# A change to a kernel

A Trainium2 kernel in Tile. Each change is traced through the code before it is run; then its result is given, and at the end why.

## The inputs

From the reference program:

~~~python
D_MODEL = 2048
BATCH = 1
SEQ = 256
DEPTH = 4
CHUNK = 64
Q_BLOCK = 128
N_MIXERS = 3
N_A = (DEPTH + 2) // 3
N_B = (DEPTH + 1) // 3
N_C = DEPTH // 3
PLE_DIM = 256
ROPE_THETA = 10000.0
EPS = 1e-6
DA_HEAD_DIM = 128
DA_V_DIM = 2 * DA_HEAD_DIM
DA_HEADS = D_MODEL // DA_V_DIM
DA_WIDTH = DA_HEADS * DA_V_DIM
MLA_NOPE = 128
MLA_ROPE = 64
MLA_V = 128
MLA_HEADS = D_MODEL // MLA_V
MLA_Q_RANK = 512
MLA_KV_RANK = 512
MLA_WIDTH = MLA_HEADS * MLA_V
LRU_WIDTH = D_MODEL
LRU_BLOCKS = 8
LRU_BLOCK = LRU_WIDTH // LRU_BLOCKS
CONV_WIDTH = 4
LRU_C = 8.0
F32 = jnp.float32
DEPTH_2 = 2
N_A_LAYERS = DEPTH_2 // 2
N_B_LAYERS = DEPTH_2 - N_A_LAYERS
SSD_EXPAND = 2
SSD_D_INNER = SSD_EXPAND * D_MODEL
SSD_HEAD_DIM = 64
SSD_N_HEADS = SSD_D_INNER // SSD_HEAD_DIM
SSD_N_GROUPS = 8
SSD_HEADS_PER_GROUP = SSD_N_HEADS // SSD_N_GROUPS
SSD_D_STATE = 128
SSD_CONV_W = 4
SSD_CHUNK = 256
SSD_BC_DIM = SSD_N_GROUPS * SSD_D_STATE
SSD_CONV_DIM = SSD_D_INNER + 2 * SSD_BC_DIM
def setup_inputs(seed=0):
    out = dict(first_inputs(seed))
    for name, value in second_inputs(seed + 1).items():
        if name != "x":
            out[name + "_2"] = value
    return out
def setup_inputs(seed=0):
    import zlib
    import numpy as np
    out = dict(_drawn_inputs(seed))
    spreads = {}
    factors = {'a_lambda_k1': 5.25,
     'a_lambda_q2': 3.025,
     'b_cq_norm': 8.0,
     'b_ckv_norm': 8.0,
     'b_q_nope_norm': 8.0,
     'b_q_rope_norm': 8.0,
     'b_k_nope_norm': 8.0,
     'b_k_rope_norm': 8.0,
     'c_b_a': 41.33,
     'c_b_x': 8.0,
     'ple_norm': 3.669,
     'ada_b_2': 8.0,
     'ln_g_2': 3.936,
     'ln_b_2': 4.018,
     'a_conv_b_2': 8.0,
     'a_D_2': 64.0,
     'a_norm_g_2': 26.151}
    for name, (base, spread) in spreads.items():
        noise = np.random.default_rng([zlib.crc32(name.encode()), seed]).standard_normal(out[name].shape)
        drawn = base * np.exp(spread * noise) if base else spread * noise
        out[name] = __import__('jax').numpy.asarray(drawn.astype(out[name].dtype))
    for name, factor in factors.items():
        out[name] = (out[name] * factor).astype(out[name].dtype)
    return out
~~~

## The kernel

This version passes the check below. Parts that the changes do not touch are left out, as marked.

~~~python
import math
from contextlib import ExitStack
import numpy as np
import concourse.bass as bass
import concourse.tile as tile
from concourse import mybir
from concourse.masks import make_identity
F32 = mybir.dt.float32
F32R = mybir.dt.float32r
I32 = mybir.dt.int32
BF16 = mybir.dt.bfloat16
AF = mybir.ActivationFunctionType
ALU = mybir.AluOpType
AX = mybir.AxisListType
P = 128
T = 256
D = 2048
EPS = 1e-6
EPS2 = 1e-5
ALPHA = 4.0 ** 0.25
BIG = 1e30
TWO_PI = 2.0 * math.pi
MAGIC = 12582912.0
WARM = 16
URGENT = 1000
_VEC_SPEC = [
# ... lines 27 to 32 left out
_VOFF = {}
_NV = 0
# ... lines 35 to 37 left out
_ROW_SPEC = [
# ... lines 39 to 41 left out
_ROFF = {}
_NR = 0
# ... lines 44 to 46 left out
_WEIGHTS = {
# ... lines 48 to 66 left out
def _cuts(name):
    return _WEIGHTS[name]
# ... lines 69 to 75 left out
        for k0 in range(0, kts, s):
# ... lines 77 to 83 left out
def _slopes():
    n = 24
    s = 2.0 ** (-8.0 * np.arange(1, n + 1) / n)
    return s.reshape(3, 8).astype(np.float32)
# ... lines 88 to 103 left out
    def f(a):
        return np.asarray(a)
    def cols(a):
        return f(a).reshape(-1, P).T
    vec = np.zeros((P, _NV), np.float32)
# ... lines 109 to 136 left out
    def __init__(self, gen, wait):
        self.gen, self.wait, self.done = gen, wait, False
    def step(self):
        try:
            self.wait = next(self.gen)
        except StopIteration:
            self.done = True
class Weight:
    def __init__(self, ap, name):
        self.ap, (self.kts, self.widths, self.step) = ap, _cuts(name)
    def part(self, n0, n, k0, k1):
        step = self.step or max(1, 2048 // n)
        c0 = k0 // step * step
        c1 = min(self.kts, c0 + step)
        assert k1 <= c1
        o = self.kts * P * n0 + c0 * P * n
        v = self.ap[o:o + (c1 - c0) * P * n].rearrange("(p k n) -> p k n", p=P, n=n)
        return v[:, k0 - c0:k1 - c0, :]
class Build:
    def __init__(self, ctx, tc, I, out):
        self.tc, self.nc, self.I, self.out = tc, tc.nc, I, out
        E = ctx.enter_context
        self.cp = E(tc.tile_pool(name="cp", bufs=1))
        self.sp = E(tc.tile_pool(name="sp", bufs=19))
        self.xp = E(tc.tile_pool(name="xp", bufs=4))
        self.wp = E(tc.tile_pool(name="wp", bufs=3))
        self.hp = E(tc.tile_pool(name="hp", bufs=3))
        self.tp = E(tc.tile_pool(name="tp", bufs=6))
        self.mp = E(tc.tile_pool(name="mp", bufs=4))
        self.rp = E(tc.tile_pool(name="rp", bufs=1))
        self.pa = E(tc.tile_pool(name="pa", bufs=2, space=bass.MemoryType.PSUM))
        self.pb = E(tc.tile_pool(name="pb", bufs=4, space=bass.MemoryType.PSUM))
        self.dp = E(tc.tile_pool(name="dp", bufs=1, space=bass.MemoryType.DRAM))
        self.phase = ExitStack()
        self.ap_ = self.phase.enter_context(tc.tile_pool(name="ada", bufs=1))
        self.jobs = []
        self.early = []
        self.late = False
        self.bg = []
# ... lines 176 to 179 left out
    def W(self, name, layer=0):
        return Weight(self.I[name][layer], name)
    def slot(self, dt=F32):
        return self.sp.tile([P, 4, T], dt, name="s", tag="s")
    def duo(self, x=False):
        if x:
            p = self.xp.tile([P, 4, 2, T], F32R, name="x", tag="x")
            return p[:, :, 0, :], p[:, :, 1, :], p
        return self.slot(F32R), self.slot(F32R)
    def tmp(self, n=512):
        t = self.tp.tile([P, 512], F32, name="t", tag="t")
        return t[:, :n]
    def small(self, shape):
        n = int(np.prod(shape[1:]))
        t = self.mp.tile([P, 16], F32, name="m", tag="m", bufs=32)
        v = t[:shape[0], :n]
        if len(shape) == 3:
            v = v.rearrange("p (a b) -> p a b", a=shape[1])
        return v
    def ps(self):
        return self.pb.tile([P, 512], F32, name="ps", tag="ps")
    def vec(self, name, i=0, n=1):
        o = _VOFF[name] + i
        return self.vecs[:, o:o + n]
    def row_load(self, dst, name, i, n, eng=None):
        o = _ROFF[name] + i
        (eng or self.nc.scalar).dma_start(out=dst, in_=self.I["row"][:, o:o + n].to_broadcast([P, n]))
    def go(self, gen, wait=0):
        j = Job(gen, wait)
        if wait <= 0:
            j.step()
        if not j.done:
            self.jobs.append(j)
        return j
    def ktick(self):
        for j in list(self.jobs):
            if j.done:
                continue
            j.wait -= 1
            if j.wait <= 0:
                j.step()
        self.jobs = [j for j in self.jobs if not j.done]
    def finish(self, *jobs):
        todo = [j for j in jobs if not j.done]
        while todo:
            for j in todo:
                j.step()
            todo = [j for j in todo if not j.done]
        self.jobs = [j for j in self.jobs if not j.done]
    def chunk_tick(self):
        self.bg_acc += self.bg_rate
        while self.bg and self.bg_acc >= 1.0:
            self.bg_acc -= 1.0
            self.bg.pop(0)()
    def load(self, src, kt, n):
        w = self.wp.tile([P, 4, 512], F32, name="w", tag="w")
        v = w[:, :, :].rearrange("p a b -> p (a b)")[:, :kt * n].rearrange("p (a b) -> p a b", a=kt)
        self.nc.sync.dma_start(out=v, in_=src)
        return v
    def split(self, w, kt, n):
        nc = self.nc
        parts = []
        half = max(1, min(kt, 1024 // n))
        for k0 in range(0, kt, half):
            k1 = min(kt, k0 + half)
            m = (k1 - k0) * n
            src = w[:, k0:k1, :].rearrange("p a b -> p (a b)")
            hi = self.hp.tile([P, 1024], F32R, name="hi", tag="hi")
            nc.scalar.activation(hi[:, :m], src, AF.Copy)
            lo = self.hp.tile([P, 1024], F32R, name="lo", tag="lo")
            nc.vector.tensor_tensor(out=lo[:, :m], in0=src, in1=hi[:, :m].bitcast(F32), op=ALU.subtract)
            for k in range(k1 - k0):
                parts.append((hi[:, k * n:(k + 1) * n], lo[:, k * n:(k + 1) * n]))
        return parts
    def chunks(self, W, kts, n0, n, merged=False):
        step = max(1, 2048 // n)
        cuts = list(range(0, kts, step)) + [kts]
        if len(self.early) == 4:
            cuts.insert(1, step // 2)
        for k0, k1 in zip(cuts[:-1], cuts[1:]):
            src = W.part(n0, n, k0, k1)
            with self.tc.high_priority(offset=self.ahead):
                if self.early:
                    self.early.pop(0)()
                w = self.load(src, k1 - k0, n)
                parts = self.split(w, k1 - k0, n)
            for k in range(k0, k1):
                yield k, parts[k - k0]
                if not merged or k % 2:
                    self.ktick()
            self.chunk_tick()
    def matB(self, W, kts, n0, n, x, outs):
        nt = (n + P - 1) // P
        for k, (hi, lo) in self.chunks(W, kts, n0, n):
            xh, xl = x(k)
            for i in range(nt):
                c0, c1 = i * P, min(n, (i + 1) * P)
                o, first, last = outs[i]
                for p, (a, b) in enumerate(((hi, xh), (hi, xl), (lo, xh))):
                    self.nc.tensor.matmul(
                        out=o, lhsT=a[:, c0:c1], rhs=b,
                        start=(k == 0 and p == 0 and first), stop=(k == kts - 1 and p == 2 and last))
    def accB(self):
        a = self.pa.tile([P, 2, 512], F32, name="acc", tag="acc")
        outs = [(a[:, i // 2, T * (i % 2):T * (i % 2) + T], i % 2 == 0, i % 2 == 1) for i in range(4)]
        return a, outs
    def groupB(self, W, kts, n0, x):
        a, outs = self.accB()
        self.matB(W, kts, n0, 512, x, outs)
        return a
    def matM(self, W, kts, n0, x):
        a = self.pa.tile([P, 2, 512], F32, name="acc", tag="acc")
        for k, (hi, lo) in self.chunks(W, kts, n0, 256, True):
            xh, _ = x(k)
            xx = x.pair(k)
            for i in range(2):
                c = slice(i * P, (i + 1) * P)
                self.nc.tensor.matmul(out=a[:, i, :], lhsT=hi[:, c], rhs=xx, start=(k == 0), stop=False)
                self.nc.tensor.matmul(out=a[:, i, :T], lhsT=lo[:, c], rhs=xh, start=False, stop=(k == kts - 1))
        return a
    def join(self, a, out):
        u = self.tmp().rearrange("p (a t) -> p a t", a=2)
        self.nc.scalar.activation(u, a[:, :, T:], AF.Copy)
        self.nc.vector.tensor_tensor(out=out, in0=a[:, :, :T], in1=u, op=ALU.add)
    def halves(self, W, kts, n0, x, out):
        for b in range(2):
            v = out[:, 2 * b:2 * b + 2, :]
            self.join(self.matM(W, kts, n0 + 256 * b, x), v)
            yield b, v
    def matA(self, W, kts, n0, n, x, outs=None):
        a = None
        if outs is None:
            a = self.pa.tile([P, 2, 512], F32, name="acc", tag="acc")
            outs = [a[:, t, :] for t in range(2)]
        for k, (hi, lo) in self.chunks(W, kts, n0, n):
            xh, xl = x(k)
            for t in range(2):
                s = slice(t * P, (t + 1) * P)
                for p, (b, w) in enumerate(((xh, hi), (xl, hi), (xh, lo))):
                    self.nc.tensor.matmul(
                        out=outs[t][:, :n], lhsT=b[:, s], rhs=w,
                        start=(k == 0 and p == 0), stop=(k == kts - 1 and p == 2))
        return a
    @staticmethod
    def xsel(slots, make=None):
        def f(k):
            j = k // 4
            if slots[j] is None:
                slots[j] = make(j)
            return slots[j][0][:, k % 4, :], slots[j][1][:, k % 4, :]
        f.pair = lambda k: slots[k // 4][2][:, k % 4].rearrange("p a t -> p (a t)")
        return f
    @staticmethod
    def four(a):
        return a.rearrange("p b (a t) -> p (b a) t", a=2)
    @staticmethod
    def flat(s):
        return s.rearrange("p a b -> p (a b)")
    def hilo(self, src, x=False):
        nc = self.nc
        d = self.duo(x)
        hi, lo = d[:2]
        nc.scalar.activation(hi, src, AF.Copy)
        nc.vector.tensor_tensor(out=lo, in0=src, in1=hi.bitcast(F32), op=ALU.subtract)
        return d
    def hilo_scaled(self, src, gcol, x=False):
        nc = self.nc
        d = self.duo(x)
        hi, lo = d[:2]
        for i in range(4):
            nc.scalar.activation(hi[:, i, :], src[:, i, :], AF.Copy, scale=gcol(i))
            nc.vector.scalar_tensor_tensor(
                out=lo[:, i, :], in0=src[:, i, :], scalar=gcol(i), in1=hi[:, i, :].bitcast(F32),
                op0=ALU.mult, op1=ALU.subtract)
        return d
    def sumsq_add(self, acc, src):
        nc = self.nc
        sq = self.slot()
        nc.scalar.activation(sq, src, AF.Square)
        f = self.flat(sq)
        if acc is None:
            acc = self.rp.tile([P, 512], F32, name="ssacc", tag="ssacc", bufs=3)
            nc.gpsimd.tensor_tensor(out=acc, in0=f[:, :512], in1=f[:, 512:], op=ALU.add)
        else:
            nc.gpsimd.tensor_tensor(out=acc, in0=acc, in1=f[:, :512], op=ALU.add)
            nc.gpsimd.tensor_tensor(out=acc, in0=acc, in1=f[:, 512:], op=ALU.add)
        return acc
    def colsum(self, out, acc):
        nc = self.nc
        ps = self.ps()
        for b in range(4):
            nc.tensor.transpose(ps[:, b * P:(b + 1) * P], acc[:, b * P:(b + 1) * P], self.ident)
        nc.vector.tensor_reduce(
            out=out, in_=ps.rearrange("p (h t f) -> p t h f", h=2, t=2), axis=AX.XY, op=ALU.add)
    def rpow(self, out, in_):
        n = 1
        for d in in_.shape[1:]:
            n *= d
        h = self.mhalf[:in_.shape[0], :n]
        if len(in_.shape) == 3:
            h = h.rearrange("p (a b) -> p a b", a=in_.shape[1])
        self.nc.gpsimd.tensor_tensor(out=out, in0=in_, in1=h, op=ALU.pow)
    def rms_r(self, acc, dim, eps):
        m = self.small([P, 2])
        if len(acc.shape) == 3:
            q = self.small([P, 2, 2])
            self.nc.gpsimd.tensor_tensor(out=q, in0=acc[:, 0:2, :], in1=acc[:, 2:4, :], op=ALU.add)
            self.nc.gpsimd.tensor_tensor(out=m, in0=q[:, 0, :], in1=q[:, 1, :], op=ALU.add)
        else:
            self.colsum(m, acc)
        self.nc.gpsimd.tensor_scalar(out=m, in0=m, scalar1=1.0 / dim, scalar2=eps, op0=ALU.mult, op1=ALU.add)
        r = self.rp.tile([P, 2], F32, name="r", tag="r", bufs=6)
        self.rpow(r, m)
        return r
    def bcast_tok(self, r, ps=None):
        ps = self.ps()[:, :T] if ps is None else ps
        for t in range(2):
            self.nc.tensor.transpose(ps[:, t * P:(t + 1) * P], r[:, t:t + 1].to_broadcast([P, P]), self.ident)
        return ps
    def norm_job(self, acc, rb=True):
        st = {}
        def g():
            st["r"] = self.rms_r(acc(), D, EPS)
            if not rb:
                return
            yield 3
            b = self.rp.tile([P, T], F32, name="rb", tag="rb", bufs=2)
            self.nc.vector.tensor_copy(out=b, in_=self.bcast_tok(st["r"]))
            st["rb"] = b
        wait, self.norm_wait = self.norm_wait, 8
        return self.go(g(), wait), st
    def setup(self):
        nc, cp, I = self.nc, self.cp, self.I
        self.h = [cp.tile([P, 4, T], F32, name=f"h{j}") for j in range(4)]
        self.ones = cp.tile([P, P], F32, name="ones")
        with self.tc.high_priority(offset=10000):
            nc.vector.memset(self.ones, 1.0)
            warm = self.ps()
            for i in range(WARM):
                nc.tensor.matmul(out=warm[:, :P], lhsT=self.ones, rhs=self.ones, start=(i == 0), stop=(i == WARM - 1))
        self.vecs = cp.tile([P, _NV], F32, name="vecs")
        posi = cp.tile([P, 2], I32, name="posi")
        self.x0 = [self.slot() for _ in range(4)]
        def load_h(j):
            nc.sync.dma_start(out=self.x0[j], in_=I["xT"][:, 4 * j:4 * j + 4, :])
        def load_first():
            load_h(0)
            nc.scalar.dma_start(out=self.vecs[:, :64], in_=I["vec"][:, :64])
        def load_rest():
            load_h(3)
            nc.sync.dma_start(out=posi, in_=I["pos"])
            nc.sync.dma_start(out=self.vecs[:, 64:], in_=I["vec"][:, 64:])
            self.inv = self.tmp(96)
            self.row_load(self.inv, "inv", 0, 96, nc.sync)
        self.early = [load_first, lambda: load_h(1), lambda: load_h(2), load_rest]
        self.mhalf = cp.tile([P, 16], F32, name="mhalf")
        nc.vector.memset(self.mhalf, -0.5)
        self.ident = cp.tile([P, P], F32, name="ident")
        make_identity(nc, self.ident)
        self.mask = cp.tile([P, P], BF16, name="mask")
        nc.vector.memset(self.mask, 0.0)
        nc.vector.memset(self.mask[0:1, 0:64], -BIG)
        self.ones16 = cp.tile([P, 64], BF16, name="ones16")
        nc.vector.memset(self.ones16, 1.0)
        self.pos = cp.tile([P, 2], F32, name="posf")
        self.posi = posi
    def lambdas(self):
        nc = self.nc
        lr = self.flat(self.slot())
        self.row_load(lr, "a_lambda_q1", 0, 1024)
# ... lines 450 to 453 left out
        nc.vector.tensor_tensor(out=prv[:, 1], in0=v[:, 2], in1=v[:, 3], op=ALU.mult)
        s = self.small([P, 4])
        nc.vector.tensor_reduce(out=s, in_=pr.rearrange("p (a e) -> p a e", a=4), axis=AX.X, op=ALU.add)
        e = self.small([P, 4])
        nc.scalar.activation(e, s, AF.Exp)
        self.nlam = self.cp.tile([P, 2], F32, name="nlam")
# ... lines 460 to 464 left out
    def rope_base(self):
# ... lines 466 to 472 left out
        self.sin = self.cp.tile([P, 2, n], F32, name="sin")
        self.cos = self.cp.tile([P, 2, n], F32, name="cos")
# ... lines 475 to 477 left out
        for dst, off, add in ((self.sin, 0.0, 0.0), (self.cos, 0.25, math.pi / 2)):
# ... lines 479 to 486 left out
            if add:
                nc.vector.tensor_scalar(out=r, in0=r, scalar1=add, scalar2=None, op0=ALU.add)
            nc.vector.tensor_scalar(out=r, in0=r, scalar1=3.141592, scalar2=-3.141592, op0=ALU.min, op1=ALU.max)
            nc.scalar.activation(dst, r, AF.Sin)
    def rope_tab(self, space, g, off, half):
        nc = self.nc
        C = space[:, 0, :].rearrange("p (t a b) -> p t a b", t=2, a=2)
        S = space[:, 1, :].rearrange("p (t a b) -> p t a b", t=2, a=2)
        g = g.rearrange("p (a b) -> p a b", a=2)
        for t in range(2):
            for a in range(2):
                nc.gpsimd.tensor_tensor(out=C[:, t, a, :], in0=self.cos[:, t, off:off + half], in1=g[:, a, :], op=ALU.mult)
                nc.vector.scalar_tensor_tensor(
                    out=S[:, t, a, :], in0=self.sin[:, t, off:off + half], scalar=(-1.0 if a == 0 else 1.0),
                    in1=g[:, 1 - a, :], op0=ALU.mult, op1=ALU.mult)
        return C, S
    def rope_apply(self, out, x, C, S, t, nh, half):
        nc = self.nc
        c = C[:, t].unsqueeze(1).to_broadcast([P, nh, 2, half])
        u = self.tmp(nh * 2 * half).rearrange("p (h a b) -> p h a b", h=nh, a=2)
        nc.gpsimd.tensor_tensor(out=u, in0=x, in1=c, op=ALU.mult)
        for a in range(2):
            s = S[:, t, a, :].unsqueeze(1).to_broadcast([P, nh, half])
            nc.vector.tensor_tensor(out=out[:, :, a, :], in0=x[:, :, 1 - a, :], in1=s, op=ALU.mult)
        nc.vector.tensor_tensor(out=out, in0=out, in1=u, op=ALU.add)
    def head_r(self, ss, r2d, r, eps, shape):
        nc = self.nc
        t, n = shape
        a = self.small([P, t, n])
        nc.gpsimd.tensor_tensor(out=a, in0=ss, in1=r2d.unsqueeze(2).to_broadcast([P, t, n]), op=ALU.mult)
        nc.gpsimd.tensor_scalar(out=a, in0=a, scalar1=1.0, scalar2=eps, op0=ALU.mult, op1=ALU.add)
        b = self.small([P, t, n])
        self.rpow(b, a)
        o = self.small([P, t, n])
        nc.gpsimd.tensor_tensor(out=o, in0=b, in1=r.unsqueeze(2).to_broadcast([P, t, n]), op=ALU.mult)
        return o
    def r2d(self, r, dim):
        q = self.rp.tile([P, 2], F32, name="r2", tag="r", bufs=6)
        self.nc.gpsimd.tensor_tensor(out=q, in0=r, in1=r, op=ALU.mult)
        self.nc.gpsimd.tensor_scalar(out=q, in0=q, scalar1=1.0 / dim, scalar2=0.0, op0=ALU.mult, op1=ALU.add)
        return q
    def tok(self, j):
        return self.flat(self.h[j]).rearrange("p (t n) -> p t n", t=2)
    def turn(self, ht):
        out = []
        for b in range(2):
            pt = self.ps()
            for i in range(2):
                for t in range(2):
                    self.nc.tensor.transpose(
                        pt[:, i * T + t * P:i * T + (t + 1) * P],
                        ht[:, t, (2 * b + i) * P:(2 * b + i + 1) * P], self.ident)
            out.append(pt)
        return out
    def gates(self, W, n0, x, rb=None):
        v = self.slot()
        for b, t in self.halves(W, 16, n0, x, v):
            if rb is not None:
                self.nc.vector.tensor_tensor(
                    out=t, in0=t, in1=rb.unsqueeze(1).to_broadcast([P, 2, T]), op=ALU.mult)
            self.nc.scalar.activation(t, t, AF.Silu)
        return v
    def gated(self, v, o):
        nc = self.nc
        hi, lo = self.duo()
        for b in range(2):
            s = slice(2 * b, 2 * b + 2)
            nc.vector.tensor_tensor(out=v[:, s, :], in0=v[:, s, :], in1=o[:, s, :], op=ALU.mult)
            nc.scalar.activation(hi[:, s, :], v[:, s, :], AF.Copy)
            nc.vector.tensor_tensor(out=lo[:, s, :], in0=v[:, s, :], in1=hi[:, s, :].bitcast(F32), op=ALU.subtract)
        return hi, lo
    def prep_first(self, src, gname, goff):
        st = {"acc": None}
        def f(j):
            v = self.hilo_scaled(src[j], lambda i: self.vec(gname, goff + 4 * j + i), True)
            st["acc"] = self.sumsq_add(st["acc"], src[j])
            return v
        return f, lambda: st["acc"]
    def prep(self, gname, goff, x=False):
        nc = self.nc
        st, jobs, out = {}, {}, {}
        def g(j):
            if "ss" not in st:
                st["ss"] = self.rp.tile([P, 4, 2], F32, name="ss", tag="ss", bufs=2)
            ht = self.tok(j)
            for t in range(2):
                sq = self.tmp()
                nc.scalar.activation(sq, ht[:, t, :], AF.Square, accum_out=st["ss"][:, j, t:t + 1])
            yield 3
            pts = self.turn(ht)
            d = self.duo(x)
            hi, lo = d[:2]
            for i in range(4):
                pv, gv = pts[i // 2][:, T * (i % 2):T * (i % 2) + T], self.vec(gname, goff + 4 * j + i)
                nc.scalar.activation(hi[:, i, :], pv, AF.Copy, scale=gv)
                nc.vector.scalar_tensor_tensor(
                    out=lo[:, i, :], in0=pv, scalar=gv, in1=hi[:, i, :].bitcast(F32), op0=ALU.mult, op1=ALU.subtract)
            out[j] = d
        def f(j):
            jobs[j] = self.go(g(j))
        def make(j):
            self.finish(jobs[j])
            return out[j]
        return f, make, lambda: st["ss"]
    def prep_modulated(self, layer):
        nc = self.nc
        jobs, out = {}, {}
        def g(j):
            yield 3
            pts = self.turn(self.tok(j))
            d = self.duo(True)
            hi, lo = d[:2]
            for i in range(4):
# ... lines 600 to 604 left out
                nc.vector.tensor_scalar(out=t, in0=pv, scalar1=sc, scalar2=sh, op0=ALU.mult, op1=ALU.add)
                nc.scalar.activation(hi[:, i, :], t, AF.Copy)
                nc.vector.tensor_tensor(out=lo[:, i, :], in0=t, in1=hi[:, i, :].bitcast(F32), op=ALU.subtract)
            out[j] = d
        def f(j):
            jobs[j] = self.go(g(j))
        def make(j):
            self.finish(jobs[j])
            return out[j]
        return f, make
    def out_proj(self, W, kts, y, prep, make=None):
        self.bg_rate = 0.57
        for j in range(4):
            a = self.matA(W, kts, 512 * j, 512, self.xsel(y, make))
            h = self.flat(self.h[j])
            self.nc.vector.tensor_tensor(out=h, in0=h, in1=self.flat(a), op=ALU.add)
            prep(j)
    def ple(self, i, make, acc, nxt):
        nc = self.nc
        pr = self.slot()
        nc.scalar.dma_start(out=pr[:, 0:2, :], in_=self.I["pT"][i])
        ph = self.slot(F32R)
        nc.scalar.activation(ph[:, 0:2, :], pr[:, 0:2, :], AF.Copy)
        nc.vector.tensor_tensor(out=ph[:, 2:4, :], in0=pr[:, 0:2, :], in1=ph[:, 0:2, :].bitcast(F32), op=ALU.subtract)
        Wg, Wp = self.W("ple_w_gate", i), self.W("ple_w_proj", i)
# ... lines 630 to 647 left out
    def layer_a(self, layer, j, x, acc, prep):
        nc = self.nc
        W = self.W("a_w_in", j)
        li = 0.8 - 0.6 * math.exp(-0.3 * layer)
        scale = P ** -0.5
        st = {}
        nj, nst = self.norm_job(acc, rb=False)
        K, Q, V, SG, RQ, Y = {}, {}, {}, {}, {}, {}
        self.bg_rate = 0.45
        def tables():
            if "k" not in st:
# ... lines 659 to 666 left out
                gs = self.rp.tile([P, 2], F32, name="gs", tag="gs", bufs=2)
# ... lines 668 to 670 left out
        def turned(which, a, t):
            C, S = st[which]
            x4 = a[:, t, :].rearrange("p (h a b) -> p h a b", h=4, a=2)
            u, v = self.tmp(), self.tmp()
            u4 = u.rearrange("p (h a b) -> p h a b", h=4, a=2)
            v4 = v.rearrange("p (h a b) -> p h a b", h=4, a=2)
            nc.vector.tensor_tensor(out=u4, in0=x4, in1=C[:, t].unsqueeze(1).to_broadcast([P, 4, 2, 64]), op=ALU.mult)
            nc.vector.tensor_tensor(
                out=v4, in0=x4[:, :, ::-1, :], in1=S[:, t].unsqueeze(1).to_broadcast([P, 4, 2, 64]), op=ALU.mult)
            nc.vector.tensor_tensor(out=v, in0=v, in1=u, op=ALU.add)
            return v
        def qk(which, dst, g, a, wait):
# ... lines 683 to 689 left out
            if which == "q":
                rs = self.rp.tile([P, 2, 2, 4], F32, name="rq", tag="rq", bufs=3)
# ... lines 692 to 798 left out
            def value():
                a = self.matA(W, 16, 2 * D + 512 * g, 512, x)
                v = self.flat(self.slot()).rearrange("p (t n) -> p t n", t=2)
                for t in range(2):
                    nc.scalar.activation(v[:, t, :], a[:, t, :], AF.Copy, scale=nst["r"][:, t:t + 1])
                V[g] = v
            def gate():
                a = self.matA(W, 16, 3 * D + 512 * g, 512, x)
                v = self.flat(self.slot()).rearrange("p (t n) -> p t n", t=2)
                for t in range(2):
                    nc.scalar.activation(v[:, t, :], a[:, t, :], AF.Silu, scale=nst["r"][:, t:t + 1])
                SG[g] = v
# ... lines 811 to 814 left out
        def close(i):
            self.finish(*heads[i])
            return Y.pop(i)
        return self.out_proj(self.W("a_w_out", j), 16, [None] * 4, prep, close)
    def layer_b(self, layer, x, acc, prep):
        nc = self.nc
        W = self.W("b_w_in")
# ... lines 822 to 825 left out
        st = {}
        self.bg_rate = 0.0
        def tables():
            tabs = self.slot()
            gr = self.tmp(P)
            self.row_load(gr[:, :64], "b_k_rope_norm", 0, 64)
            self.row_load(gr[:, 64:], "b_q_rope_norm", 0, 64)
            st["k"] = self.rope_tab(tabs[:, 0:2, :P], gr[:, :64], 64, 32)
            st["q"] = self.rope_tab(tabs[:, 0:2, P:], gr[:, 64:], 64, 32)
            st["kpe"] = tabs[:, 3, :]
        def latent(n, gname, av):
# ... lines 837 to 846 left out
            keep = self.rp.tile([P, 2], F32, name="rl", tag="rl", bufs=2)
            nc.gpsimd.tensor_copy(out=keep, in_=rr.rearrange("p a b -> p (a b)"))
            lat[n][1] = keep
        def kpe(kp):
# ... lines 851 to 876 left out
            nc.scalar.activation(st["kpe"], kpp[:, :T], AF.Copy)
        def latents(n, gname):
            v = self.slot()
            for _ in self.halves(W, 16, 512 * n, x, v):
                pass
            return self.go(latent(n, gname, v))
# ... lines 883 to 891 left out
        def nope(a, rq, hw):
            o = []
            for t in range(2):
                qn = self.tmp(2 * P)
                nc.vector.tensor_tensor(
                    out=qn.rearrange("p (h e) -> p h e", h=2),
                    in0=a[:, t, :2 * hw].rearrange("p (h e) -> p h e", h=2)[:, :, :P],
                    in1=rq[:, t, :].unsqueeze(2).to_broadcast([P, 2, P]), op=ALU.mult)
                o.append(qn)
            return o
        def nope_T(qns, gname, dst, c0):
            pt = self.ps()
            for t in range(2):
                for h in range(2):
                    nc.tensor.transpose(
                        pt[:, h * T + t * P:h * T + (t + 1) * P], qns[t][:, h * P:(h + 1) * P], self.ident)
            nc.scalar.activation(self.flat(dst[:, c0:c0 + 2, :]), pt, AF.Copy, scale=self.vec(gname))
# ... lines 909 to 1019 left out
        def gate(q):
            a = self.ps()
            self.matB(W, 16, 1088 + 256 * q, 256, x, [(a[:, :T], True, False), (a[:, T:], False, True)])
            if q % 2 == 0:
                sg[q // 2] = self.slot()
            t = sg[q // 2][:, 2 * (q % 2):2 * (q % 2) + 2, :]
            nc.vector.tensor_tensor(
                out=t, in0=a.rearrange("p (a b) -> p a b", a=2), in1=nst["rb"].unsqueeze(1).to_broadcast([P, 2, T]), op=ALU.mult)
            nc.scalar.activation(t, t, AF.Silu)
        def close(j):
            self.finish(pairs[2 * j], pairs[2 * j + 1])
            hi, lo = self.slot(F32R), self.slot(F32R)
            o = oT.pop(j)
            for b in range(2):
                v = slice(2 * b, 2 * b + 2)
                nc.vector.tensor_tensor(out=o[:, v, :], in0=o[:, v, :], in1=sg[j][:, v, :], op=ALU.mult)
                nc.scalar.activation(hi[:, v, :], o[:, v, :], AF.Copy)
                nc.vector.tensor_tensor(out=lo[:, v, :], in0=o[:, v, :], in1=hi[:, v, :].bitcast(F32), op=ALU.subtract)
            return hi, lo
        def heads(m):
            u = self.go(uq(m, self.matA(Wuq, 4, 384 * m, 384, xq)))
            k = self.go(ukv(m, self.matA(Wukv, 4, 512 * m, 512, xkv)))
            pend[m] = (u, k)
            pairs[m] = self.go(pair(m), 11)
# ... lines 1044 to 1053 left out
    def softplus(self, out, x, neg, tmps):
# ... lines 1055 to 1068 left out
        nc.vector.scalar_tensor_tensor(out=out, in0=u, scalar=2.0, in1=z, op0=ALU.mult, op1=ALU.add)
    def conv4(self, dst, src, wname, nct, ct, bias):
        nc = self.nc
        nc.scalar.activation(dst, src, AF.Identity, bias=bias, scale=self.vec(wname, 3 * nct + ct))
        for s in (1, 2, 3):
            nc.vector.scalar_tensor_tensor(
                out=dst[:, s:], in0=src[:, :T - s], scalar=self.vec(wname, (3 - s) * nct + ct), in1=dst[:, s:],
                op0=ALU.mult, op1=ALU.add)
    def layer_c(self, layer, x, acc, prep):
        nc = self.nc
        W = self.W("c_w_in")
# ... lines 1080 to 1082 left out
        sp4 = self.rp.tile([P, 16], F32, name="sp4", tag="sp4")
        tm = self.tmp(64)
        self.softplus(sp4, self.vec("c_lambda", 0, 16), True, [tm[:, 0:16], tm[:, 16:32], tm[:, 32:48]])
        sp8 = self.rp.tile([P, 16], F32, name="sp8", tag="sp8")
        nc.vector.tensor_scalar(out=sp8, in0=sp4, scalar1=-8.0, scalar2=None, op0=ALU.mult)
        nc.vector.tensor_scalar(out=sp4, in0=sp4, scalar1=4.0, scalar2=None, op0=ALU.mult)
        XC, XCS, HS = {}, {}, {}
        self.bg_rate = 0.0
        def conv(g):
            xc = self.slot()
            u = self.slot()
            for b, v in self.halves(W, 16, 512 * g, x, u):
                self.finish(nj)
                nc.vector.tensor_tensor(
                    out=v, in0=v, in1=nst["rb"].unsqueeze(1).to_broadcast([P, 2, T]), op=ALU.mult)
                for i in (2 * b, 2 * b + 1):
                    ct = 4 * g + i
                    self.conv4(xc[:, i, :], u[:, i, :], "c_conv_w", 16, ct, self.vec("c_conv_b", ct))
            XC[g] = xc
            XCS[g] = self.hilo(xc)
        def recur(g):
            xh, xl = XCS[g]
            gates = []
            for Wz, bname in ((Wa, "c_b_a"), (Wx, "c_b_x")):
                qs = [self.ps(), self.ps()]
                w = self.wp.tile([P, 4, 512], F32, name="w", tag="w")
# ... lines 1109 to 1146 left out
        def xb(g):
            conv(g)
            rj[g] = self.go(recur(g), 15)
        def gate(g):
            v = self.gates(W, D + 512 * g, x, nst["rb"])
            self.finish(rj[g])
            y.append(self.gated(v, HS.pop(g)))
# ... lines 1154 to 1159 left out
    def ada_setup(self):
        nc = self.nc
        self.sc = self.cp.tile([P, 16], F32, name="siluc")
        nc.scalar.activation(self.sc, self.vec("c_2", 0, 16), AF.Silu)
        self.mod = self.cp.tile([P, 96], F32, name="mod")
        st = {}
        def total(layer, q, acc):
            yield 4
            ps = self.ps()
            for i in range(4):
                nc.tensor.transpose(ps[:, i * P:(i + 1) * P], acc[:, i * P:(i + 1) * P], self.ident)
            m = self.small([P, 4])
            nc.vector.tensor_reduce(out=m, in_=ps.rearrange("p (i k) -> p i k", i=4), axis=AX.X, op=ALU.add)
            o = 48 * layer + 4 * q
            nc.vector.scalar_tensor_tensor(
                out=self.mod[:, o:o + 4], in0=m, scalar=(1.0 if q >= 4 else 0.0), in1=self.vec("ada_b_2", o, 4),
                op0=ALU.add, op1=ALU.add)
        def piece(layer, q, k):
            def f():
                src = self.W("ada_w_2", layer).part(512 * q, 512, 2 * k, 2 * k + 2)
                if self.late:
                    w = self.flat(self.slot()).rearrange("p (a n) -> p a n", a=2)
                    nc.sync.dma_start(out=w, in_=src)
                else:
                    with self.tc.high_priority(offset=self.ahead):
                        w = self.ap_.tile([P, 2, 512], F32, name="aw", tag="aw")
                        nc.sync.dma_start(out=w, in_=src)
                if k == 0 and self.late:
                    st["acc"] = self.rp.tile([P, 512], F32, name="ssacc", tag="ssacc", bufs=3)
                elif k == 0:
                    st["acc"] = self.ap_.tile([P, 512], F32, name="aacc", tag="aacc", bufs=1)
                for i in range(2):
                    c = self.sc[:, 2 * k + i:2 * k + i + 1]
                    if k == 0 and i == 0:
                        nc.vector.tensor_scalar(out=st["acc"], in0=w[:, i, :], scalar1=c, scalar2=None, op0=ALU.mult)
                    else:
                        nc.vector.scalar_tensor_tensor(
                            out=st["acc"], in0=w[:, i, :], scalar=c, in1=st["acc"], op0=ALU.mult, op1=ALU.add)
                if k == 7:
                    st["job"] = self.go(total(layer, q, st["acc"]))
# ... lines 1200 to 1205 left out
    def flush_bg(self, left):
        while len(self.bg) > left:
            self.bg.pop(0)()
            if "job" in self.ada_st:
                self.finish(self.ada_st["job"])
        if "job" in self.ada_st:
            self.finish(self.ada_st["job"])
# ... lines 1213 to 1225 left out
    def ln_scale(self, wait):
        def g():
            for j in range(4):
                self.nc.gpsimd.tensor_scalar(
                    out=self.h[j], in0=self.h[j], scalar1=ALPHA, scalar2=0.0, op0=ALU.mult, op1=ALU.add)
                yield 4
        return self.go(g(), wait)
    def ln_group(self, j, acc, layer, st):
        nc = self.nc
        h = self.h[j]
        av = self.four(acc)
        if j == 0:
            st["shift"] = self.slot()
            st["s1"] = self.rp.tile([P, 512], F32, name="ssacc", tag="ssacc", bufs=3)
            st["s2"] = self.rp.tile([P, 512], F32, name="ssacc", tag="ssacc", bufs=3)
# ... lines 1241 to 1243 left out
        def add(i):
            g = self.mod[:, 48 * layer + 32 + 4 * j + i:48 * layer + 33 + 4 * j + i]
            nc.vector.scalar_tensor_tensor(
                out=h[:, i, :], in0=av[:, i, :], scalar=g, in1=h[:, i, :], op0=ALU.mult, op1=ALU.add)
        def square(b):
            sq = self.tmp()
            nc.scalar.activation(sq, self.flat(h[:, 2 * b:2 * b + 2, :]), AF.Square)
            return sq
        def squares():
            for b in range(2):
                hb = self.flat(h[:, 2 * b:2 * b + 2, :])
                sq = square(b)
                if j == 0 and b == 0:
                    nc.gpsimd.tensor_copy(out=s1, in_=hb)
                    nc.vector.tensor_copy(out=s2, in_=sq)
                else:
                    nc.gpsimd.tensor_tensor(out=s1, in0=s1, in1=hb, op=ALU.add)
                    nc.vector.tensor_tensor(out=s2, in0=s2, in1=sq, op=ALU.add)
        def total(ps, v, start, stop):
            nc.tensor.matmul(out=ps[:, :T], lhsT=self.ones, rhs=v, start=start, stop=stop)
        def first():
            f = self.flat(h)
            s = self.tmp()
# ... lines 1267 to 1279 left out
        def partial():
            yield 8
            st["ps1"], st["ps2"] = self.ps(), self.ps()
            for k in range(2):
                total(st["ps1"], s1[:, k * T:(k + 1) * T], k == 0, False)
                total(st["ps2"], s2[:, k * T:(k + 1) * T], k == 0, False)
# ... lines 1286 to 1304 left out
    def ln_stats(self, st, late):
# ... lines 1306 to 1321 left out
        rs = self.rp.tile([P, T], F32, name="rb", tag="rb", bufs=2)
        nc.scalar.activation(rs, rb, AF.Copy)
        mr = self.rp.tile([P, T], F32, name="rb", tag="rb", bufs=2)
        nc.gpsimd.tensor_tensor(out=mr, in0=mu, in1=rs, op=ALU.mult)
        return rb, rs, mr, mu, late
    def ln_gb(self, j, i, layer):
        n = 16 * layer + 4 * j + i
        return self.vec("ln_g_2", n), self.vec("ln_b_2", n)
    def center(self, j, mu):
        for i in range(4):
            h = self.h[j][:, i, :]
            self.nc.vector.tensor_tensor(out=h, in0=h, in1=mu, op=ALU.subtract)
# ... lines 1334 to 1370 left out
    def layer_s(self, x):
        nc = self.nc
        W = self.W("a_in_w_2")
# ... lines 1374 to 1379 left out
        scr = self.dp.tile([64, T], F32, name="scr")
        self.bg_rate = 0.0
        def steps(dp):
# ... lines 1383 to 1389 left out
            A = self.small([64, 1])
# ... lines 1391 to 1409 left out
        def conv_group(c0, ct0):
            d = self.slot()
            u = self.slot()
            for b, _ in self.halves(W, 16, c0, x, u):
                for i in (2 * b, 2 * b + 1):
                    self.conv4(d[:, i, :], u[:, i, :], "a_conv_w_2", 48, ct0 + i, self.vec("a_conv_b_2", ct0 + i))
                v = self.flat(d[:, 2 * b:2 * b + 2, :])
                nc.scalar.activation(v, v, AF.Silu)
            return d
        cbs = {}
        BC = {}
# ... lines 1421 to 1434 left out
        for q in range(2):
            BC["B", q] = conv_group(4096 + 4096 + 512 * q, 32 + 4 * q)
            BC["C", q] = conv_group(4096 + 5120 + 512 * q, 40 + 4 * q)
            cj.append(self.go(cb_job(q), 6))
        def ssd(g, xT):
            self.finish(sj, cj[g // 4])
            tok = self.flat(self.slot()).rearrange("p (t n) -> p t n", t=2)
# ... lines 1442 to 1508 left out
        def z_group(g):
            z = self.gates(W, 512 * g, x)
            self.finish(gj[g])
            zj[g] = self.go(z_job(g, z))
# ... lines 1513 to 1519 left out
        def y2(j):
            self.finish(zj[j])
            return self.hilo(ys.pop(j), x=(j < 4))
# ... lines 1523 to 1526 left out
        st = {}
        s1, s2 = (self.small([P, 2, 4]) for _ in range(2))
        nm0, p1, p2, tot, dm, v, r, nmr = (self.small([P, 2]) for _ in range(8))
        def row(j):
            ps = self.ps()
            for i in range(4):
                c = 48 * layer + 32 + 4 * j + i
                nc.tensor.transpose(ps[:, i * P:(i + 1) * P], self.mod[:, c:c + 1].to_broadcast([P, P]), self.ident)
            st["row"] = self.tmp()
            nc.scalar.activation(st["row"], ps, AF.Copy)
            yield 0
# ... lines 1538 to 1575 left out
    def layer_d(self, ln):
# ... lines 1577 to 1579 left out
        E = 128.0
# ... lines 1581 to 1584 left out
        dpool = self.phase.enter_context(self.tc.tile_pool(name="dilt", bufs=1))
        dt = dpool.tile([P, 3, 384], F32, name="dil")
# ... lines 1587 to 1589 left out
        def mk(j):
            if j == 0:
                with self.tc.high_priority(offset=URGENT):
                    self.finish(self.go(self.ln_turn(0, 0, *ln, ops)))
                for q in (1, 2, 3):
                    jobs[q] = self.go(self.ln_turn(q, 0, *ln, ops), 4 * q - 3)
            else:
                self.finish(jobs[j])
            return ops[j]
        x = self.xsel([None] * 4, mk)
        KT, V, QT = {}, {}, {}
        def featB(Wm, c0, xf):
            s = self.slot()
            for _ in self.halves(Wm, 16, c0, xf, s):
                pass
            return s
# ... lines 1606 to 1621 left out
        def head(h):
# ... lines 1623 to 1627 left out
            for d in range(3):
                sc = self.ps()
                q, k = QT[d, hf][:, c, :], KT[d, hf][:, c, :]
                nc.tensor.matmul(out=sc[:, 0:P], lhsT=q[:, 0:P], rhs=k[:, 0:P], start=True, stop=True)
                nc.tensor.matmul(out=sc[:, P:384], lhsT=q[:, P:T], rhs=k, start=True, stop=True)
                sl = float(slopes[d, h]) * math.sqrt(E)
                nc.vector.scalar_tensor_tensor(
                    out=e0[:, d, :], in0=dil[d][:, 0:P], scalar=sl, in1=sc[:, 0:P], op0=ALU.mult, op1=ALU.add)
                nc.vector.scalar_tensor_tensor(
                    out=e1[:, d, :], in0=dil[d][:, P:], scalar=sl, in1=sc[:, P:384], op0=ALU.mult, op1=ALU.add)
            mx, nm, sm, rs_ = (self.small([P, 2]) for _ in range(4))
            nc.vector.tensor_reduce(out=mx[:, 0:1], in_=s0, axis=AX.X, op=ALU.max)
            nc.vector.tensor_reduce(out=mx[:, 1:2], in_=s1[:, :768], axis=AX.X, op=ALU.max)
            nc.gpsimd.tensor_scalar(out=nm, in0=mx, scalar1=-scale, scalar2=0.0, op0=ALU.mult, op1=ALU.add)
            for t, v in ((0, s0), (1, s1[:, :768])):
                nc.scalar.activation(v, v, AF.Exp, bias=nm[:, t:t + 1], scale=scale, accum_out=sm[:, t:t + 1])
            nc.vector.reciprocal(rs_, sm)
            for t, v in ((0, s0), (1, s1[:, :768])):
# ... lines 1646 to 1648 left out
            for d in range(3):
# ... lines 1650 to 1653 left out
                wT = self.tmp(384)
                nc.scalar.activation(wT, pw[:, :384], AF.Copy)
                wts.append(wT)
            yield 3
# ... lines 1658 to 1668 left out
        for hf in range(2):
            for d in range(3):
                QT[d, hf] = featB(Wi, 1024 * d + 512 * hf, x2)
            heads[hf] = [self.go(head(4 * hf + i), 3 + i * (8 if hf == 0 else 5)) for i in range(4)]
        lj = self.ln_scale(2)
        y = []
        for g in range(2):
            v = self.gates(Wi, 3072 + 512 * g, x2)
            self.finish(*heads[g])
            y.append(self.gated(v, oT.pop(g)))
        self.finish(lj)
        st = {}
        for j in range(4):
            self.ln_group(j, self.groupB(Wo, 8, 512 * j, self.xsel(y)), 1, st)
        r = self.ln_stats(st, 3)
        for j in range(4):
            self.ln_apply(j, 1, r)
            nc.sync.dma_start(out=self.out[:, 4 * j:4 * j + 4, :], in_=self.h[j])
def build(tc, I, out, stages="0123SD"):
    with ExitStack() as ctx:
        b = Build(ctx, tc, I, out)
        b.setup()
        prelude = [b.rope_base, b.lambdas, b.ada_setup]
        ln = None
        prep, acc = b.prep_first(b.x0, "norm_gain", 0)
        def run():
            for f in prelude:
                f()
                yield 2
            for j in range(4):
                tc.nc.scalar.dma_start(out=b.tok(j), in_=I["xt"][j])
                yield 2
        def make(j, prep=prep):
            if j == 0:
                b.go(run(), 16)
            return prep(j)
        for n, s in enumerate(stages):
            if s in "0123":
                i = int(s)
                x = b.xsel([None] * 4, make)
                pf, pmake, pacc = b.prep("ple_norm", 16 * i)
                layer = (b.layer_a, b.layer_b, b.layer_c)[i % 3]
                args = (i, i // 3, x, acc, pf) if i % 3 == 0 else (i, x, acc, pf)
                layer(*args)
                if i == 3:
                    mf, make = b.prep_modulated(0)
                    def nxt(j, mf=mf):
                        if j == 0:
                            b.flush_bg(96)
                        mf(j)
                else:
                    nxt, make, acc = b.prep("norm_gain", 16 * (i + 1), x=True)
                b.ple(i, pmake, pacc, nxt)
            elif s == "S":
                ln = b.layer_s(b.xsel([None] * 4, make))
            else:
                b.layer_d(ln)
        b.finish(*b.jobs)
        b.phase.close()
def kernel(**inputs):
# ... lines 1729 to 1732 left out
    I = {}
    feed = {}
    for name, a in arrays.items():
        feed[f"in_{name}_dram"] = a
        I[name] = nc.dram_tensor(f"in_{name}_dram", a.shape, mybir.dt.from_np(a.dtype), kind="ExternalInput").ap()
    out = nc.dram_tensor("out_0_dram", (P, 16, T), F32, kind="ExternalOutput").ap()
# ... lines 1739 to 1744 left out
~~~

## The check

Each version is built for the chip and then run in the instruction-level simulator with its race detector on. The run must end, and the outputs must be finite and agree with the reference within bounds. A version can fail by a data race, a semaphore race, a deadlock, NaN or inf, wrong values, a read of memory that it has not written, or a refusal by the build. The simulator fills memory that was never written with NaN and refuses most reads of bytes that still belong to an earlier tile. Tile gives a tile its slot at its first write; tiles of one tag take their slots in the order in which the code first writes them, while other ready work may be reordered; a deadlock over slots is found when the kernel is built.

## Change 1, to the kernel above

~~~diff
--- before.py
+++ after.py
@@ -236,10 +236,10 @@
         v = w[:, :, :].rearrange("p a b -> p (a b)")[:, :kt * n].rearrange("p (a b) -> p a b", a=kt)
         self.nc.sync.dma_start(out=v, in_=src)
         return v
-    def split(self, w, kt, n):
+    def split(self, w, kt, n, width=1024):
         nc = self.nc
         parts = []
-        half = max(1, min(kt, 1024 // n))
+        half = max(1, min(kt, width // n))
         for k0 in range(0, kt, half):
             k1 = min(kt, k0 + half)
             m = (k1 - k0) * n
@@ -254,7 +254,8 @@
     def chunks(self, W, kts, n0, n, merged=False):
         step = max(1, 2048 // n)
         cuts = list(range(0, kts, step)) + [kts]
-        if len(self.early) == 4:
+        first = len(self.early) == 6
+        if first:
             cuts.insert(1, step // 2)
         for k0, k1 in zip(cuts[:-1], cuts[1:]):
             src = W.part(n0, n, k0, k1)
@@ -262,7 +263,9 @@
                 if self.early:
                     self.early.pop(0)()
                 w = self.load(src, k1 - k0, n)
-                parts = self.split(w, k1 - k0, n)
+                if first and k0 == 0:
+                    self.early.pop(0)()
+                parts = self.split(w, k1 - k0, n, 512 if first and k0 == 0 else 1024)
             for k in range(k0, k1):
                 yield k, parts[k - k0]
                 if not merged or k % 2:
@@ -415,23 +418,24 @@
         with self.tc.high_priority(offset=10000):
             nc.vector.memset(self.ones, 1.0)
             warm = self.ps()
+            nc.scalar.activation(self.small([P, 1]), self.ones[:, 0:1], AF.Copy)
             for i in range(WARM):
                 nc.tensor.matmul(out=warm[:, :P], lhsT=self.ones, rhs=self.ones, start=(i == 0), stop=(i == WARM - 1))
         self.vecs = cp.tile([P, _NV], F32, name="vecs")
         posi = cp.tile([P, 2], I32, name="posi")
         self.x0 = [self.slot() for _ in range(4)]
-        def load_h(j):
-            nc.sync.dma_start(out=self.x0[j], in_=I["xT"][:, 4 * j:4 * j + 4, :])
+        def load_x(j, i0=0, i1=4):
+            nc.sync.dma_start(out=self.x0[j][:, i0:i1, :], in_=I["xT"][:, 4 * j + i0:4 * j + i1, :])
         def load_first():
-            load_h(0)
+            load_x(0, 0, 2)
             nc.scalar.dma_start(out=self.vecs[:, :64], in_=I["vec"][:, :64])
         def load_rest():
-            load_h(3)
+            load_x(3)
             nc.sync.dma_start(out=posi, in_=I["pos"])
             nc.sync.dma_start(out=self.vecs[:, 64:], in_=I["vec"][:, 64:])
             self.inv = self.tmp(96)
             self.row_load(self.inv, "inv", 0, 96, nc.sync)
-        self.early = [load_first, lambda: load_h(1), lambda: load_h(2), load_rest]
+        self.early = [load_first, lambda: load_x(0, 2, 4), lambda: load_x(1), lambda: load_x(2), load_rest, lambda: None]
         self.mhalf = cp.tile([P, 16], F32, name="mhalf")
         nc.vector.memset(self.mhalf, -0.5)
         self.ident = cp.tile([P, P], F32, name="ident")
@@ -556,12 +560,18 @@
             nc.vector.tensor_tensor(out=lo[:, s, :], in0=v[:, s, :], in1=hi[:, s, :].bitcast(F32), op=ALU.subtract)
         return hi, lo
     def prep_first(self, src, gname, goff):
-        st = {"acc": None}
+        st = {}
         def f(j):
-            v = self.hilo_scaled(src[j], lambda i: self.vec(gname, goff + 4 * j + i), True)
-            st["acc"] = self.sumsq_add(st["acc"], src[j])
-            return v
-        return f, lambda: st["acc"]
+            return self.hilo_scaled(src[j], lambda i: self.vec(gname, goff + 4 * j + i), True)
+        def squares():
+            st["ss"] = self.rp.tile([P, 4, 2], F32, name="ss", tag="ss", bufs=2)
+            for j in range(4):
+                self.nc.sync.dma_start(out=self.tok(j), in_=self.I["xt"][j])
+            for j in range(4):
+                for t in range(2):
+                    sq = self.tmp()
+                    self.nc.scalar.activation(sq, self.tok(j)[:, t, :], AF.Square, accum_out=st["ss"][:, j, t:t + 1])
+        return f, squares, lambda: st["ss"]
     def prep(self, gname, goff, x=False):
         nc = self.nc
         st, jobs, out = {}, {}, {}
@@ -1688,19 +1698,17 @@
     with ExitStack() as ctx:
         b = Build(ctx, tc, I, out)
         b.setup()
-        prelude = [b.rope_base, b.lambdas, b.ada_setup]
+        prelude = [b.ada_setup, b.rope_base, b.lambdas]
         ln = None
-        prep, acc = b.prep_first(b.x0, "norm_gain", 0)
+        prep, squares, acc = b.prep_first(b.x0, "norm_gain", 0)
         def run():
+            squares()
+            yield 1
             for f in prelude:
                 f()
-                yield 2
-            for j in range(4):
-                tc.nc.scalar.dma_start(out=b.tok(j), in_=I["xt"][j])
-                yield 2
         def make(j, prep=prep):
             if j == 0:
-                b.go(run(), 16)
+                b.go(run(), 13)
             return prep(j)
         for n, s in enumerate(stages):
             if s in "0123":
~~~

### Trace

1. The diff, hunk by hunk.
 - `split` gains `width=1024`, which sets `half`; tags `hi` and `lo`.
 - `chunks`: `first` is now `len(self.early) == 6`. The first chunk pops a second callback after its weight load and splits with width 512.
 - `setup`: one ScalarE Copy of `self.ones[:, 0:1]` into a fresh `small` tile (tag `m`). `load_h` becomes `load_x(j, i0, i1)`. `x0[0]` arrives in two DMAs, and `early` holds six callbacks.
 - `prep_first`: `sumsq_add` is gone. `squares()` loads `xt` into `self.h[j]`, then makes eight Square activations into `tmp` (tag `t`) with `accum_out` in an `ss` tile `[P,4,2]`.
 - `build`: the prelude order becomes ada_setup, rope_base, lambdas; `run` starts at wait 13 with squares, yields 1, then runs all three; the scalar-queue `xt` loads are removed.

2. Does each early load precede its first use? With n=512 and kts=16, `step` is 4 and the cuts are [0,4,8,12,16], then [0,2,4,8,12,16]. Chunk 0-2 pops `load_first` (x0[0][:,0:2] and vecs[:, :64]) and, after the weight load, `load_x(0,2,4)`. Chunk 2-4 pops `load_x(1)`, chunk 4-8 `load_x(2)`, chunk 8-12 `load_rest`, chunk 12-16 the empty lambda. That is 2+1+1+1+1 = 6, so nothing is left over and no pop meets an empty list. The consumer calls `x(0)` only after the yield, so `hilo_scaled` reads all four columns of x0[0] after both DMAs have been traced. `x(4)` needs x0[1], traced one chunk earlier; `x(8)` and `x(12)` are likewise one chunk behind x0[2] and x0[3]. The slices are `4*j+0:4*j+2` and `4*j+2:4*j+4`, which cover 0..3 without a gap.

3. Is `self.early` of length 6 at a second `chunks` call? After the first call it is empty, so `first` is False and the width is 1024 from then on. Which call comes first in `layer_a` is in left-out lines. The old list of four needed four or more chunks, which a 512-wide group gives; a 256-wide one would have cut [0,4,8,16] and left a callback over.

4. Split with width 512: kt=2, n=512 gives half = 1, hence two `hi` and two `lo` tiles, each with m=512 written. The parts read `[0:512]` of each, all written. `hp` has three buffers: chunk 0 holds two, chunk 2-4 holds one (half=2), chunk 4-8 needs two and takes those freed by the k=0 and k=1 matmuls. Those matmuls depend on x0[0], the vecs and the `x` tiles, none of which needs a later `hi` slot. No circle forms.

5. The added ScalarE Copy reads `ones`, written by the VectorE memset two lines above. Its output is `[128,1]` in a tile of tag `m` with 32 buffers, and no one reads it, so the slot simply frees. Its operands are SBUF fp32 on both sides, legal for ScalarE.

6. When does `squares` run relative to its users? `make(0)` is called at k=0 and registers `run` with wait 13. The thirteenth `ktick` comes after k=12, in the last chunk. It traces the `ss` tile, four sync DMAs and eight activations. `st["ss"]` exists from then. The norm job calls `acc()` on its first step: with an initial `norm_wait` of 13 or less it would step first and find no key. That initial value is in the left-out part of `__init__`. The old version needed all four `sumsq_add` calls, the last at `x(12)`, so it needed tick 13 or later. Only the exact value 13 would work before and break now, because `nj` sits ahead of `run` in `self.jobs`. A `finish` after the whole group comes after tick 13 as well. This remains a narrow unseen point and shows no failure.

7. Shape and meaning of the sum. The old `acc` was `[P,512]` and went through `colsum`. The new one has three dims, so `rms_r` takes the other branch: q = acc[:,0:2,:] + acc[:,2:4,:], then m = q[:,0,:] + q[:,1,:], the sum over j for each t. `tok(j)[:, t, :]` holds 512 features of a token per partition, four groups make D=2048, and `rms_r` divides by that. All eight cells `[j,t]` are written. This is the form that `prep` already gives to `rms_r`. The result stays `[P,2]` by token.

8. Tag `t` has six buffers. `self.inv` takes one in `load_rest` (traced at k0=8) and is still needed by `rope_base`, while `squares` asks for eight more. Can the eighth wait for inv's release, whose reader comes later? Slots come from a free pool, and each `sq` is free once its activation has finished, having no reader. Five slots therefore rotate: sq0 to sq4 take them, sq5 reuses the first free. `inv` keeps its own, and rope_base then starts with five available. The order of first writes, inv then the squares then rope_base's tiles, agrees with the trace.

9. Could the sync queue lock up? The four `xt` DMAs write `h` tiles with one buffer each that nothing wrote before, so they need no release. High-priority weight loads may pass them, but a load held for a `w` slot is not ready, and the DMAs stay ready. The activations depend only on these DMAs. The `ss` tag has two buffers: this tile ends at the norm job, long before `out_proj` requests the ple one.

10. Moving the prelude. At tick 14 (after k=13) all three functions run. `rope_base` needs `posi` and `inv`, `ada_setup` the `c_2` columns, lambdas its own row loads; `load_rest` traced the first ones at k0=8, and vecs[:, 64:] with them. `yield 1` gives wait 1 and hence the next tick. The order among the three touches no shared product in the printed lines: `sc` and `mod` come from vecs, `sin` and `cos` from pos. The left-out bodies of rope_base, lambdas and ada_setup cannot be checked further.

11. Background pieces. `bg_acc` grows even while `bg` is empty. After five chunks at 0.45 it is 2.25, so two pieces run at the end of the first group; formerly the list appeared at tick 20 with 2.7 and two ran then. Totals later are the same, so `flush_bg(96)` meets the same list. Each piece reads `self.sc`, written earlier in the trace. `aw` has one buffer, and the second piece waits only for the first piece's VectorE reads.

12. Removed blocks. `sumsq_add` took `slot` and `ssacc` buffers; their absence only frees space, and `x0` still has its readers in `hilo_scaled`. The scalar-queue `xt` loads are replaced by sync ones into the same views, before the first `out_proj` add to `h`. The Trainium skill's DMA page says a reader must wait for the DMA's completion semaphore; Tile records that dependency through the `h` tiles.

13. Weighing: no fault is found. The riskiest new access is the norm job's read of `st["ss"]`, which is closed by `b.go(run(), 13)` for any initial wait above 13. Next is the use of eight `t` tiles beside the live `inv`, closed by the free-pool slots. The forecast is a pass, with a small reserve for the unseen wait and bodies.

Verdict before the run: it passes the check (chance of passing: 88 in 100).

### Result

The version passed the check. It also gave the right result on a Trainium2 chip.

## Why change 1 passed

A near version read memory that it had not written, or went out of bounds:

~~~text
RuntimeError: Attempt to read data for sbuf tensor s_117 (id: 14) accessed memory that's uninitialized
~~~

From that version to this one:

~~~diff
--- before.py
+++ after.py
@@ -255,5 +255,5 @@
         step = max(1, 2048 // n)
         cuts = list(range(0, kts, step)) + [kts]
-        first = len(self.early) == 5
+        first = len(self.early) == 6
         if first:
             cuts.insert(1, step // 2)
@@ -264,4 +264,6 @@
                     self.early.pop(0)()
                 w = self.load(src, k1 - k0, n)
+                if first and k0 == 0:
+                    self.early.pop(0)()
                 parts = self.split(w, k1 - k0, n, 512 if first and k0 == 0 else 1024)
             for k in range(k0, k1):
@@ -434,5 +436,5 @@
             self.inv = self.tmp(96)
             self.row_load(self.inv, "inv", 0, 96, nc.sync)
-        self.early = [load_first, lambda: load_x(0, 2, 4), lambda: load_x(1), lambda: load_x(2), load_rest]
+        self.early = [load_first, lambda: load_x(0, 2, 4), lambda: load_x(1), lambda: load_x(2), load_rest, lambda: None]
         self.mhalf = cp.tile([P, 16], F32, name="mhalf")
         nc.vector.memset(self.mhalf, -0.5)
~~~

The fragile place is `x0[0]`, whose load is now cut in two. The first `x(0)` makes `hilo_scaled` read all four column blocks `src[:, i, :]`, so `load_x(0, 2, 4)` must be issued in the code before the first `yield k, parts[k - k0]`. The rule comes from the code: Tile orders a read after the writes traced before it, so a write traced later cannot feed it.

In the passing version chunk 0-2 runs `load_first`, then the weight load, then the second `self.early.pop(0)()` under `if first and k0 == 0:`. Both halves are written in trace order before the read. The later chunks pop `load_x(1)`, `load_x(2)`, `load_rest` and the empty lambda, 2+1+1+1+1 = 6, matching `len(self.early) == 6`.

The near version popped once per chunk. Chunk 0-2 ran only `load_first`, and `load_x(0, 2, 4)` came with chunk 2-4, after `x(0)` had read blocks 2 and 3. The message, an uninitialized read of `s_117`, fits: `x0` comes from `slot()`, which names its tiles `s`. That `s_117` is `x0[0]` is likely; the message does not name the instruction. Its other loads still came before `x(4)`, `x(8)` and `x(12)`. The extra pop is the cure; the new count and the empty lambda keep the test for the first call in step.

The trace in hindsight. Step 2 decided it: it places both halves of `x0[0]` before `hilo_scaled` and counts the six pops, which is exactly where the near version failed. Step 13 ranks the norm job's read of `st["ss"]` as riskiest, while the run shows the split load was the place that broke. The pass settles the open point of step 6: the norm job did not step before `squares` had made `st["ss"]`. Steps 3, 6, 10 and 11 leaned on left-out lines: the first call in `layer_a`, the initial `norm_wait`, the bodies of the prelude, and the initial `bg_acc` with the filling of `bg`. The chip run gave the right result as well.

To carry over. When one tile's load is split into several callbacks that a loop pops one at a time, list which pop happens before the first traced read and check that together those pops write every column block the read covers.
